# A change to a kernel

A Trainium2 kernel in raw Bass. Each change is traced through the code before it is run; then its result is given, and at the end why.

## The inputs

From the reference program:

~~~python
D_MODEL = 1024
BATCH = 1
SEQ = 256
DEPTH = 1
HEAD_DIM = 64
N_HEADS_MOBA = 8
N_HEADS_SB = 8
D_MOBA = N_HEADS_MOBA * HEAD_DIM
D_SB = N_HEADS_SB * HEAD_DIM
MOBA_BLOCK = 256
MOBA_TOP_K = 3
Q_CHUNK = 128
ROPE_THETA = 500000.0
ROPE_DIM = HEAD_DIM // 4
D_FF = 2816
FFN_RES = 0.5
EPS = 1e-6
D_IN = 3 * D_MOBA + 3 * D_SB + 2 * D_MODEL
NEG = -1e30
N_HEADS_FOX = 8
N_HEADS_DSA = 8
N_IDX_HEADS = 8
IDX_DIM = 64
TOPK_MAX = 256
Q_BLOCK = 128
N_BUCKETS = 32
MAX_DISTANCE = 128
NEG_INF = -1e30
FOX_W = N_HEADS_FOX * HEAD_DIM
DSA_W = N_HEADS_DSA * HEAD_DIM
IDX_Q_W = N_IDX_HEADS * IDX_DIM
IN_SPLITS = (FOX_W, FOX_W, FOX_W, N_HEADS_FOX,
             DSA_W, HEAD_DIM, HEAD_DIM,
             IDX_Q_W, IDX_DIM, N_IDX_HEADS,
             D_MODEL, D_MODEL)
IN_WIDTH = 3 * FOX_W + N_HEADS_FOX + DSA_W + 2 * HEAD_DIM + IDX_Q_W + IDX_DIM + N_IDX_HEADS + 2 * D_MODEL
_drawn_inputs = setup_inputs
def setup_inputs(seed=0):
    out = dict(first_inputs(seed))
    for name, value in second_inputs(seed + 1).items():
        if name != "x":
            out[name + "_2"] = value
    return out
def setup_inputs(seed=0):
    import zlib
    import numpy as np
    out = dict(_drawn_inputs(seed))
    spreads = {}
    factors = {'b_gate': 8.0,
     'ffn1_norm_2': 4.404,
     'mix_norm_2': 3.404,
     'b_forget_2': 41.151,
     'fox_q_norm_2': 8.0,
     'fox_k_norm_2': 8.0,
     'dsa_q_norm_2': 8.0,
     'dsa_k_norm_2': 8.0,
     'ffn2_norm_2': 7.235,
     'rel_bias_2': 3.108}
    for name, (base, spread) in spreads.items():
        noise = np.random.default_rng([zlib.crc32(name.encode()), seed]).standard_normal(out[name].shape)
        drawn = base * np.exp(spread * noise) if base else spread * noise
        out[name] = __import__('jax').numpy.asarray(drawn.astype(out[name].dtype))
    for name, factor in factors.items():
        out[name] = (out[name] * factor).astype(out[name].dtype)
    return out
~~~

## The kernel

This version passes the check below. Parts that the changes do not touch are left out, as marked.

~~~python
from contextlib import ExitStack
import concourse.bass as bass
from concourse import mybir
F32 = mybir.dt.float32
F32R = mybir.dt.float32r
I32 = mybir.dt.int32
ALU = mybir.AluOpType
ACT = mybir.ActivationFunctionType
AX_X = mybir.AxisListType.X
P = 128
SEQ = 256
DM = 1024
FF = 2816
HD = 64
NH = 8
HW = NH * HD
KC = DM // P
TT = SEQ // P
NB = 512
CH = 256
NCH = FF // CH
# ... lines 22 to 25 left out
SLOTS = 4
RAWS = 6
UNIT = 2048
# ... lines 29 to 33 left out
BASE = {}
# ... lines 35 to 40 left out
TILES = {"F0": 0, "M0": 4, "F1": 20, "F2": 23, "M1": 27, "F3": 43}
FIRST = {"F0": 1, "F1": 0, "F2": 1, "F3": 0}
# ... lines 43 to 48 left out
def steps_of(phase):
    b = BASE[phase]
    if phase[0] == "F":
        s = [[b + 2 * c, b + 2 * c + 1] for c in range(NCH)]
        d = b + 2 * NCH
        return s + [[u for u in (d + i, d + i + 1) if u < d + NCH] for i in range(0, NCH, 2)]
    return [[b + 2 * j, b + 2 * j + 1] for j in range(MIX_UNITS // 2)]
PHASES = ("F0", "M0", "F1", "F2", "M1", "F3")
STEPS = [(ph, i, us) for ph in PHASES for i, us in enumerate(steps_of(ph))]
def next_units(phase, i):
    n = next(k for k, s in enumerate(STEPS) if s[:2] == (phase, i)) + 1
# ... lines 60 to 66 stand in the diff
        out = [(10, "TR", ("qa", 0)), (11, "TR", ("ka", 0)), (12, "TR", ("qa", 1)), (14, "TR", ("ka", 1))]
        out += [(t, "SM", ("moba", h)) for h, t in enumerate((13, 15, 16, 17, 19, 20, 21, 22))]
        out += [(18, "TR", ("qb", 0)), (23, "TR", ("kb", 0)), (24, "TR", ("qb", 1)), (26, "TR", ("kb", 1))]
        out += [(t, "SB", ("sb", h)) for h, t in enumerate((25, 27, 28, 30, 31, 33, 34, 36))]
    else:
        out = [(6, "TR", ("iq", 0)), (7, "TR", ("iq", 1)), (9, "TR", ("ik", 0)), (12, "CU", ())]
        out += [(t, "IX", h) for h, t in enumerate((10, 10, 11, 11, 12, 13, 13, 14))]
        out += [(16, "TR", ("fq", 0)), (17, "TR", ("dk", 0)), (18, "TR", ("fq", 1))]
        out += [(19, "TR", ("fk", 0)), (20, "TR", ("fk", 1))]
        out += [(t, "SM", ("fox", h)) for h, t in enumerate((21, 22, 23, 24, 25, 26, 27, 28))]
# ... lines 77 to 81 left out
STACKED = ("qa", "kb", "iq", "fq", "dq")
# ... lines 83 to 92 left out
        for slot, kind, what in items_of(b):
# ... lines 94 to 123 left out
C_ID, C_CAUSAL, C_PAST, C_ONE, C_LE, C_GE, C_ALL = 0, 128, 512, 896, 1024, 1152, 1280
def build(nc, a, out):
    ctx = ExitStack()
    with ctx:
        def sb(name, shape, dt=F32):
            return ctx.enter_context(nc.sbuf_tensor(name, shape, dt))
        def sem(name):
            return ctx.enter_context(nc.semaphore(name))
        banks = ctx.enter_context(nc.psum_tensor("banks", [P, 8, NB], F32))
        bank = [banks[:, i, :] for i in range(8)]
        w_hi = [sb(f"w_hi{i}", [P, UNIT], F32R) for i in range(SLOTS)]
        landing = ExitStack()
        with landing:
            raw = [landing.enter_context(nc.sbuf_tensor(f"raw{i}", [P, UNIT], F32))[:] for i in range(RAWS)]
        w_lo = [sb(f"w_lo{i}", [P, UNIT], F32R) for i in range(RAWS)]
# ... lines 139 to 141 left out
        xT_hi, xT_lo = xT[:, :, 0, :], xT[:, :, 1, :]
# ... lines 143 to 147 left out
        with hid:
            hT_hi = hid.enter_context(nc.sbuf_tensor("hT_hi", [P, FF // P, SEQ], F32R))
            hT_lo = hid.enter_context(nc.sbuf_tensor("hT_lo", [P, FF // P, SEQ], F32R))
        mix = ctx.enter_context(ExitStack())
        def mb(name, shape, dt=F32):
            return mix.enter_context(nc.sbuf_tensor(name, shape, dt))
# ... lines 154 to 162 left out
        with split_soft:
            soft_hi, soft_lo = ([split_soft.enter_context(nc.sbuf_tensor(f"{n}{i}", [P, SC], F32R)) for i in range(2)]
# ... lines 165 to 209 left out
        half_rstd = mean_sq
# ... lines 211 to 225 left out
        pair_rows = [gate[:, i, DM + NB:2 * DM].rearrange("p (a s) -> p a s", a=2) for i in range(2)]
        onehot = gate[0:32, 1, 0:SC]
        gain_rows = gain[0][0:KC, 0:P]
        gain_cols = lgf[:, 0:KC]
        gain_zf = gate[:, 1, 0:DM]
        tri_ge = gate[:, 1, DM:DM + P]
        lag_rows = gate[0:NH, 1, SC:2 * SC]
        raw_in = [sem(f"raw_in{i}") for i in range(RAWS)]
        hi_done = sem("hi_done")
# ... lines 235 to 248 stand in the diff
        gained = sem("gained")
        x_turned = sem("x_turned")
        xT_hi_done = sem("xT_hi_done")
        xT_lo_done = sem("xT_lo_done")
# ... lines 253 to 328 left out
        stored = sem("stored")
        warm = hT_lo[:, 20:22, :]
        ident = const[:, C_ID:C_ID + P]
# ... lines 332 to 338 left out
        ffn_w = [("ffn1_w_gate", "ffn1_w_up", "ffn1_w_down"), ("ffn2_w_gate", "ffn2_w_up", "ffn2_w_down"),
# ... lines 340 to 348 left out
        Q_FFN = [(0, 0), (0, 1), (1, 0), (1, 1)]
# ... lines 350 to 356 left out
        def acc_bank(ph, tt, n):
            return bank[4 + 2 * tt + n] if ph[0] == "F" else bank[2 * n + tt]
# ... lines 359 to 362 left out
        def wait_quarter(eng, ph, q):
            if ph[0] == "F":
                if q < 3:
                    eng.wait_ge(tile_done, TILES[ph] + FIRST[ph] + q + 1)
                else:
                    eng.wait_ge(unit_used, BASE[ph] + FFN_UNITS)
            elif q % 2 == 0:
                eng.wait_ge(tile_done, TILES[ph] + PROJ + 4 + q // 2 + 1)
            else:
                eng.wait_ge(unit_used, BASE[ph] + MIX_UNITS - 2 + 2 * (q // 2))
        def wait_chunk(eng, ph, j, tt):
            if tt == 0:
                eng.wait_ge(tile_done, TILES[ph] + j + 1)
            else:
                eng.wait_ge(unit_used, BASE[ph] + 2 * j + 2)
        def gate_half(t):
            return t[:].rearrange("p (k n) -> p k n", k=4)[:, :, 0:CH]
        def up_half(t):
            return t[:].rearrange("p (k n) -> p k n", k=4)[:, :, CH:2 * CH]
# ... lines 382 to 412 left out
        def head_norm(eng, link, src, n):
# ... lines 414 to 416 left out
            while w > 1:
# ... lines 418 to 420 left out
                link(eng.tensor_tensor(dst4, rows4[:, :, :, 0:w], rows4[:, :, :, w:2 * w], ALU.add))
            link(rsqrt(eng, link, 1, hss_p[:, 0:TT * n], hss_p[:, 0:TT * n], TT * n, 1.0 / HD))
            for tt in range(TT):
                ins = eng.tensor_tensor(src[:, tt, :].rearrange("p (h d) -> p h d", d=HD),
                                        src[:, tt, :].rearrange("p (h d) -> p h d", d=HD),
                                        hss_p[:, tt * n:(tt + 1) * n].rearrange("p (h o) -> p h o", o=1)
                                        .to_broadcast([P, n, HD]), ALU.mult)
            return ins
        block = ctx.enter_context(nc.Block())
# ... lines 430 to 450 stand in the diff
                w = w.rearrange("(k p) n -> p k n", p=P)
                h = rows // 2
                for s in range(2):
                    put(u, slot[:, s * h:(s + 1) * h, :], w[:, r0 + s * h:r0 + (s + 1) * h, c0:c0 + width])
            def load_narrow(u, hf):
                free(u)
                slot = raw[u % RAWS][:, 0:4 * NW].rearrange("p (k n) -> p k n", k=4)
                w = a["w_in_2"].rearrange("(k p) n -> p k n", p=P)[:, 4 * hf:4 * hf + 4, :]
                put(u, slot[:, :, 0:8], w[:, :, 1536:1544])
# ... lines 460 to 476 stand in the diff
                        load_rows(a[ffn_w[f][2]], u0 + 2 * NCH + d, 2 * d, 2, 0, DM)
                    continue
                b = int(ph[1])
                w_in = a[("w_in", "w_in_2")[b]]
                for j in range(PROJ):
                    for hf in range(2):
                        if proj_at[b][j] is None:
                            load_narrow(u0 + 2 * j + hf, hf)
                        else:
                            load_rows(w_in, u0 + 2 * j + hf, 4 * hf, 4, proj_at[b][j], NB)
                for s in range(2):
                    for n in range(2):
                        load_rows(a[branch_w[b][s]], u0 + 20 + 2 * s + n, 0, 4, n * NB, NB)
# ... lines 490 to 500 stand in the diff
                for odd, r in ((0, slice(HD, P)), (1, slice(0, HD))):
                    for half in range(2):
# ... lines 503 to 510 stand in the diff
                               .rearrange("(p o) -> p o", o=1)).then_inc(pos_in, 16)
            for k in range(1, 8):
                m = nc.gpsimd.memset(freq[:, k:k + 1], INV_FREQ[k])
# ... lines 514 to 516 left out
            pool.wait_ge(hi_done, 4)
            pool.dma_start(const[:, P:C_ONE], a["consts"][:, P:C_ONE]).then_inc(const_in, 16)
            pool.dma_start(tri_le, a["consts"][:, C_LE:C_GE]).then_inc(const_in, 16)
            for m in range(1, 7):
                if m >= 2:
                    pool.wait_ge(gain_in, 16 * (m - 1))
                    pool.wait_ge(gained, 4 * (5 if m == 5 else m - 1))
                pool.dma_start(gain[m % 2][:], a[gains[m]].partition_broadcast(P)).then_inc(gain_in, 16)
                if m == 1:
# ... lines 526 to 530 left out
                    pool.wait_ge(unit_used, BASE["F0"] + FFN_UNITS)
# ... lines 532 to 538 left out
                if m == 5:
                    pool.wait_ge(unit_used, BASE["F2"] + FFN_UNITS)
# ... lines 541 to 582 left out
        def _(act):
# ... lines 584 to 601 left out
            def first_x_hi(j):
                act.wait_ge(x_turned, j + 1)
                for i in range(2):
                    k = 2 * j + i
                    ins = act.activation(xT_hi[:, k, :], bank[4 + j][:, i * SEQ:(i + 1) * SEQ], ACT.Copy,
                                         scale=gain_cols[:, k:k + 1])
                ins.then_inc(xT_hi_done, 1)
            def square(g, after):
                for tt in range(TT):
                    act.wait_ge(gained, after[tt])
# ... lines 612 to 625 left out
            def first_silu(ph):
                for tt in range(TT):
                    if tt == 0:
                        act.wait_ge(tile_done, TILES[ph] + 1)
                    else:
                        act.wait_ge(unit_used, BASE[ph] + 2)
# ... lines 632 to 634 left out
            def first_hidden_hi(ph):
                act.wait_ge(h_turned, FIRST_OF[ph] + 1)
                act.activation(hT_hi[:, 0:2, :], bank[2].rearrange("p (k t) -> p k t", k=2), ACT.Copy).then_inc(hT_hi_done, 1)
            def rstd_rows_in(ph):
                act.wait_ge(rows_mm, FFN_OF[ph] + 1)
                act.activation(rstd_rows, bank[3][:, 0:SEQ], ACT.Copy).then_inc(rows_copied, 1)
            def low(ph, c, p):
# ... lines 642 to 644 left out
                else:
                    act.wait_ge(unit_used, BASE[ph] + 2 * c + 2)
# ... lines 647 to 651 left out
                act.activation(low_part, banks[:, b:b + 2, SEQ:NB], ACT.Copy).then_inc(low_copied, 1)
# ... lines 653 to 657 left out
            def pair_round(ph, c, p):
                n = pairs_before(ph, c) + p
                act.wait_ge(pair_h, n + 1)
                act.activation(hT_hi[:, 2 * c + p, :], pair_rows[p][:, 0, :], ACT.Copy).then_inc(pair_hi, 1)
            def ffn(ph):
# ... lines 663 to 679 stand in the diff
                squares(ph)
                if ph != "F2":
                    split_hi(u0 + 3)
                if ph in FIRST_OF:
                    act.wait_ge(rstd_done, GAIN_OF[ph] + 1)
                    first_silu(ph)
                    split_hi(u0 + 4)
                    first_hidden_hi(ph)
                    split_hi(u0 + 5)
# ... lines 689 to 706 left out
                for s in range(NCH + 1, NCH + 6):
                    for u in next_units(ph, s):
                        split_hi(u)
                    if ph == "F0" and s == NCH + 1:
                        act.wait_ge(vrow_mm, 1)
                        act.activation(lag_rows, bank[1][0:NH, 0:SC], ACT.Copy).then_inc(vrow_sb, 1)
# ... lines 713 to 716 left out
            def mixer(b):
# ... lines 718 to 725 left out
                def evac(j, tts=(0, 1)):
# ... lines 727 to 732 left out
                    for tt in tts:
                        src = bank[2 * (j % 2) + tt]
                        wait_chunk(act, ph, j, tt)
                        if b == 0:
                            if j in (2, 5):
                                mv((v_a, v_b)[j // 3][:, tt, :], src[:], True)
                            else:
                                c0 = HW * (j % 3)
# ... lines 741 to 750 left out
                        else:
                            c0 = {0: 0, 2: 0, 3: 512, 5: 0}[j]
# ... lines 753 to 765 left out
                def turn(it):
                    name, half = it.what
                    act.wait_ge(scored, it.i + 1)
                    S = bank[4 + it.i % 2]
# ... lines 770 to 776 left out
                    dst = stat[half] if name in STACKED else twice[half]
                    for odd in range(2):
                        r = slice(HD * odd, HD * odd + HD)
                        src = S[r, :].rearrange("p (k t) -> p k t", k=2)
# ... lines 781 to 926 left out
        def _(dve):
# ... lines 928 to 932 left out
            def split_lo(u):
                n = 4 * NW if u in (NARROW, NARROW + 1) else UNIT
                dve.wait_ge(hi_done, u + 1)
                r = u % RAWS
                dve.tensor_tensor(w_lo[r][:, 0:n], raw[r][:, 0:n], w_hi[u % SLOTS][:, 0:n], ALU.subtract).then_inc(lo_done, 1)
            def residual(ph, q):
# ... lines 939 to 948 left out
                dve.tensor_tensor(xg[:, tt, c], x[:, tt, c], w, ALU.mult).then_inc(gained, 1)
            def turned_lo(ph, q):
                tt, n = quarters(ph)[q]
                dve.wait_ge(xT_hi_done, 4 * PREP_OF[ph] + q + 1)
                t = slice(tt * P, (tt + 1) * P)
                dve.tensor_tensor(xT_lo[:, 4 * n:4 * n + 4, t],
                                  bank[turn_banks(ph)[q]][:].rearrange("p (k t) -> p k t", k=4),
                                  xT_hi[:, 4 * n:4 * n + 4, t], ALU.subtract).then_inc(xT_lo_done, 1)
            def first_x_lo(j):
                dve.wait_ge(xT_hi_done, j + 1)
                for i in range(2):
                    k = 2 * j + i
                    ins = dve.scalar_tensor_tensor(xT_lo[:, k, :], bank[4 + j][:, i * SEQ:(i + 1) * SEQ],
                                                   gain_cols[:, k:k + 1], xT_hi[:, k, :], ALU.mult, ALU.subtract)
                ins.then_inc(xT_lo_done, 1)
            def seam(ph):
# ... lines 965 to 969 left out
                if ph == "F0":
                    dve.memset(warm[:, 0, 0:P].bitcast(F32), 0.0).then_inc(warm_set, 1)
                    dve.memset(ones, 1.0)
# ... lines 973 to 990 stand in the diff
                for what in order:
                    (residual if what[0] == "r" else turned_lo)(ph, int(what[1]))
            def rms(g):
                dve.wait_ge(squared, 2 * (g + 1))
                rsqrt(dve, link, 0, rstd[:, 2 * g:2 * g + 2], ss[:, 2 * g:2 * g + 2], 2, 1.0 / DM).then_inc(rstd_done, 1)
                dve.wait_ge(rstd_done, g + 1)
            def two_norms():
                r3, r4 = rstd[:, 6:8], rstd[:, 8:10]
                for tt in range(TT):
                    dve.wait_ge(squared, 6 + tt + 1)
                    dve.tensor_tensor(x[:, tt, :], x[:, tt, :], gain[1][:], ALU.mult).then_inc(gained, 2)
# ... lines 1002 to 1007 left out
                rsqrt(dve, link, 0, rstd[:, 6:10], ss[:, 6:10], 4, 1.0 / DM).then_inc(rstd_done, 1)
# ... lines 1009 to 1015 left out
            def first_hidden(ph):
                for tt in range(TT):
                    dve.wait_ge(silu_done, 2 * FIRST_OF[ph] + tt + 1)
                    dve.tensor_tensor(hs[tt], bank[tt][:, CH:2 * CH], gsil[tt], ALU.mult).then_inc(h_done, 1)
            def first_hidden_lo(ph):
                dve.wait_ge(hT_hi_done, FIRST_OF[ph] + 1)
                dve.tensor_tensor(hT_lo[:, 0:2, :], bank[2].rearrange("p (k t) -> p k t", k=2),
                                  hT_hi[:, 0:2, :], ALU.subtract).then_inc(hT_lo_done, 1)
# ... lines 1024 to 1031 left out
            def pair_sum(ph, c, p):
# ... lines 1033 to 1035 left out
                dve.tensor_tensor(pair_rows[p], banks[:, b:b + 2, 0:SEQ], low_part, ALU.add).then_inc(pair_summed, 1)
# ... lines 1037 to 1053 left out
            def ffn(ph):
                u0 = BASE[ph]
# ... lines 1056 to 1107 left out
            def mixer(b):
                ph = ("M0", "M1")[b]
                g = GAIN_OF[ph]
                u0 = BASE[ph]
# ... lines 1112 to 1131 left out
                def mean_heads(k):
                    c = norm_part(k)
                    rows = head_sums[:, c][:, 0:16].rearrange("p (t h) -> p t h", t=TT)
# ... lines 1135 to 1223 left out
                def sb_keep(it):
                    dve.wait_ge(softplus, it.sbs + 1)
                    k = it.m % 2
                    t, hi, lo = soft[k], soft_hi[k], soft_lo[k]
# ... lines 1228 to 1237 left out
                def accumulate(it):
                    h = it.what
                    dve.wait_ge(read_a, it.read)
                    for tt, c in ((0, slice(0, P)), (1, slice(P, SC))):
                        wt = ifw[:, 8 * tt + h:8 * tt + h + 1]
                        src = soft[it.ix % 2][:, c]
# ... lines 1244 to 1249 left out
                def top_round(k):
                    for tt, c in ((0, slice(0, P)), (1, slice(P, SC))):
                        src = index if k == 0 else work
# ... lines 1253 to 1271 left out
                def turn_rest(it):
# ... lines 1273 to 1276 left out
                    S = bank[4 + it.i % 2]
# ... lines 1278 to 1288 left out
                    for odd in range(2):
                        r, o = slice(HD * odd, HD * odd + HD), slice(HD * (1 - odd), HD * (1 - odd) + HD)
                        src = S[r, :].rearrange("p (k t) -> p k t", k=2)
# ... lines 1292 to 1294 left out
                        hi = (stat if name in STACKED else twice)[half][r, odd:4:2, :]
                        lo = stat[half][o, odd:4:2, :] if name in STACKED else rest[half][r, odd:4:2, :]
# ... lines 1297 to 1303 left out
                def merge(br, qs=range(4)):
                    for q in qs:
# ... lines 1306 to 1313 left out
                        dst = xg[:, tt, c] if br == 0 else gt
# ... lines 1315 to 1386 left out
                def merged_lo(q):
# ... lines 1388 to 1390 left out
                    dve.tensor_tensor(xT_lo[:, 4 * n:4 * n + 4, t],
                                      bank[4 + q][:].rearrange("p (k t) -> p k t", k=4),
                                      xT_hi[:, 4 * n:4 * n + 4, t], ALU.subtract).then_inc(mT_lo, 1)
# ... lines 1394 to 1400 left out
                split_lo(u0 + 26)
                split_lo(u0 + 27)
                for u in next_units(ph, 13):
                    split_lo(u)
            ffn("F0")
            mixer(0)
            ffn("F1")
# ... lines 1408 to 1424 stand in the diff
            def four(u, tt, dst, k0, first, last, n=NB, hi=xT_hi, lo=xT_lo):
                for k4 in range(4):
                    mh, ml = rows(u, n, k4, 0, n)
                    m = three(dst, lambda z, k=k0 + k4: z[:, k, tt * P:(tt + 1) * P], hi, lo, mh, ml,
                              first and k4 == 0, last and k4 == 3)
                return m
            def turn_x(ph, q):
                tt, n = quarters(ph)[q]
                pe.wait_ge(gained, 4 * (3 if ph == "F2" else GAIN_OF[ph]) + q + 1)
# ... lines 1434 to 1436 left out
                ins.then_inc(x_turned, 1)
# ... lines 1438 to 1441 left out
            def warm_up():
                pe.wait_ge(warm_set, 1)
                for _ in range(WARM[0]):
                    zeros()
                pe.wait_ge(ident_in, 16)
                pe.wait_ge(gain_row_in, 16)
# ... lines 1448 to 1499 stand in the diff
                for q in range(2, 4):
                    turn_x(ph, q)
                batch(0, 1)
                batch(1, 0)
                batch(1, 1)
            def pair_products(ph, c, hf, p, low):
                u, b = BASE[ph] + 2 * c + hf, pair_banks(c, p)
                for s in range(2):
                    for k4 in range(4):
                        k = 4 * hf + k4
                        mh, ml = rows(u, NB, k4, s * CH + p * P, P)
                        first = k == 0 and low == (c == 0)
                        if low:
                            m = pe.matmul(bank[b + s][:, 0:SEQ], ml, xT_hi[:, k, :], start=first, stop=False,
                                          skip_group_check=c == 0)
# ... lines 1515 to 1527 left out
            def pair_chunk(ph, c):
                u = BASE[ph] + 2 * c
                pe.wait_ge(lo_done, u + 1)
# ... lines 1531 to 1537 left out
                m.then_inc(unit_used, 1)
# ... lines 1539 to 1541 left out
            def pair_second(ph, c):
                pe.wait_ge(lo_done, BASE[ph] + 2 * c + 2)
# ... lines 1544 to 1548 left out
                pair_products(ph, c, 1, 1, False).then_inc(unit_used, 1)
            def first_chunk(ph, tt, hf):
                u = BASE[ph] + hf
                pe.wait_ge(lo_done, u + 1)
                pe.wait_ge(xT_lo_done, 4 * PREP_OF[ph] + quarters(ph).index((tt, hf)) + 1)
                m = four(u, tt, bank[tt][:], 4 * hf, hf == 0, hf == 1)
                if tt == 1:
                    m.then_inc(unit_used, 1)
                elif hf == 1:
                    m.then_inc(tile_done, 1)
            def first_pairs(ph):
                u, x0 = BASE[ph], 4 * PREP_OF[ph]
                turn_x(ph, 2)
                pe.wait_ge(lo_done, u + 1)
                pe.wait_ge(xT_hi_done, x0 + 2)
                pair_products(ph, 0, 0, 0, True)
                pe.wait_ge(xT_lo_done, x0 + 2)
# ... lines 1566 to 1568 left out
                pair_products(ph, 0, 0, 1, False).then_inc(unit_used, 1)
                pe.wait_ge(lo_done, u + 2)
                pe.wait_ge(xT_lo_done, x0 + 4)
# ... lines 1572 to 1574 left out
                pair_products(ph, 0, 1, 1, True).then_inc(unit_used, 1)
# ... lines 1576 to 1589 left out
            def ffn(ph):
# ... lines 1591 to 1596 left out
                for d in range(NCH):
                    u = BASE[ph] + 2 * NCH + d
                    pe.wait_ge(lo_done, u + 1)
                    if d < FIRST[ph]:
                        pe.wait_ge(hT_lo_done, FIRST_OF[ph] + 1)
                    else:
                        pe.wait_ge(pair_lo, pairs_before(ph, d) + 2)
                    if d == 0:
                        pe.wait_ge(pair_summed, pairs_before(ph, NCH - 1))
# ... lines 1606 to 1617 stand in the diff
                        pe.wait_ge(pair_summed, pairs_before(ph, NCH - 1) + 1)
                        pe.matmul(bank[1][0:NH, 0:SC], lgt[0:32, 0:NH], onehot, start=True, stop=True)\
                            .then_inc(vrow_mm, 1)
            def mixer(b):
                ph = ("M0", "M1")[b]
                u0 = BASE[ph]
# ... lines 1624 to 1633 left out
                def sum_rows(it):
                    pe.wait_ge(rows_ready, 3)
                    S = score_bank(it)
# ... lines 1637 to 1639 left out
                def turn(it):
# ... lines 1641 to 1654 left out
                    S = score_bank(it)
                    if name in ("dk", "ik"):
                        rows = dk_rows[:] if name == "dk" else xg[:, :, 640:768]
# ... lines 1658 to 1661 left out
                    c0 = {"qa": 0, "ka": 512, "qb": 0, "kb": 512, "iq": 0, "fq": 0, "fk": 512, "dq": 0}[name]
# ... lines 1663 to 1668 left out
                def operands(it):
                    kind, h = it.what if it.kind != "IX" else ("idx", it.what)
                    k, j = divmod(h, 4)
                    st = stat[k][:, j, :]
# ... lines 1673 to 1681 left out
                def scores(it):
# ... lines 1683 to 1685 left out
                    S = score_bank(it)
                    if it.kind == "SB":
                        st, m1, m2, both = operands(it)
# ... lines 1689 to 1692 left out
                    elif it.kind == "SM":
                        st, m1, m2, both = operands(it)
# ... lines 1695 to 1698 left out
                    else:
                        st, m1, m2 = operands(it)
# ... lines 1701 to 1723 left out
                def sb_sum(it):
# ... lines 1725 to 1728 left out
                    hi, lo = soft_hi[it.m % 2], soft_lo[it.m % 2]
# ... lines 1730 to 1733 left out
                def head_pair(it):
# ... lines 1735 to 1743 left out
                    pe.matmul(O0[:, P:SEQ], values(was, 1), w0[:, SEQ:SC], start=True, stop=False,
                              skip_group_check=True)
                    pe.matmul(O1, values(it, 0), w1[:, 0:SEQ], start=True, stop=False, skip_group_check=True)
                    pe.matmul(O0, values(was, 0), w0[:, 0:SEQ], start=False, stop=True, skip_group_check=True)
                    pe.matmul(O1[:, P:SEQ], values(it, 1), w1[:, SEQ:SC], start=False, stop=True,
                              skip_group_check=True).then_inc(head_out, 2)
# ... lines 1750 to 1767 left out
                def branch(br, q):
# ... lines 1769 to 1775 left out
                    for k4 in range(4):
                        if q == 0 and k4 % 2 == 0:
                            pe.wait_ge(y_lo, 4 * b + 2 * br + k4 // 2 + 1)
                        mh, ml = rows(u, NB, k4)
# ... lines 1780 to 1877 left out
~~~

## The check

Each version is built for the chip and then run in the instruction-level simulator with its race detector on. The run must end, and the outputs must be finite and agree with the reference within bounds. A version can fail by a data race, a semaphore race, a deadlock, NaN or inf, wrong values, a read of memory that it has not written, or a refusal by the build. The simulator fills memory that was never written with NaN and refuses most reads of bytes that still belong to an earlier tile. The race detector takes semaphore waits and drains, with what follows from them, as order. Queue order serves between TensorE's matmuls and transposes, except in the row-tile case below; on another engine it does not order a compute instruction's write after an earlier compute instruction's read, whatever the distance. It also counts as data races, when nothing orders them, two engines on one PSUM bank and 32-partition quadrant, reads included; two matmuls from different row tiles of one tiling mode into one bank and quadrant; and two Pool instructions in which different Q7 cores both read or both write the same 16 partitions, the cores being counted from each operand's start partition. A wait on an engine's compute instruction covers its earlier compute instructions. Most reads of SBUF or PSUM bytes last written under another tensor's name are refused, padding included.

## Change 1, to the kernel above

~~~diff
--- before.py
+++ after.py
@@ -60,7 +60,7 @@
     return STEPS[n][2] if n < len(STEPS) else []
 def landed(u):
     n = sum(DMAS + (v in (NARROW, NARROW + 1)) for v in range(u % RAWS, u + 1, RAWS))
-    return 16 * (n - (u % RAWS < 2))
+    return 16 * (n - (2 if u % RAWS == 0 else 0))
 Y_AT = [(37, 38, 40, 42), (37, 38, 40, 43)]
 def items_of(b):
     if b == 0:
@@ -235,14 +235,17 @@
         lo_done = sem("lo_done")
         unit_used = sem("unit_used")
         tile_done = sem("tile_done")
-        first_half = [sem("first_half0"), sem("first_half1")]
+        gate_in = [[sem(f"gate_in{u}{i}") for i in range(2)] for u in range(2)]
+        up_in = [sem("up_in0"), sem("up_in1")]
+        up_hi = sem("up_hi")
+        up_lo = sem("up_lo")
         gain_row_in = sem("gain_row_in")
         row_spread = sem("row_spread")
         gain_copied = sem("gain_copied")
         first_half_hi = [sem("first_half_hi0"), sem("first_half_hi1")]
         first_half_lo = sem("first_half_lo")
         warm_set = sem("warm_set")
-        x_in = [sem("x_in0"), sem("x_in1")]
+        x_in = [sem(f"x_in{j}") for j in range(4)]
         ident_in = sem("ident_in")
         const_in = sem("const_in")
         gain_in = sem("gain_in")
@@ -430,21 +433,25 @@
         MIX_IN = 16 * 10
         @block.sync
         def _(sp):
-            def load_x(n):
-                c = slice(n * NB, (n + 1) * NB)
-                sp.dma_start(x[:, :, c], a["x"][0].rearrange("(t p) d -> p t d", p=P)[:, :, c]).then_inc(x_in[n], 16)
+            def load_x(j):
+                c = slice(2 * j * P, 2 * (j + 1) * P)
+                sp.dma_start(x[:, :, c], a["x"][0].rearrange("(t p) d -> p t d", p=P)[:, :, c]).then_inc(x_in[j], 16)
+            def load_first(u, s, i, signal):
+                w = a[ffn_w[0][s]].rearrange("(k p) (c n) -> p k c n", p=P, n=CH)
+                k = 4 * u + 2 * i
+                sp.dma_start((gate_half, up_half)[s](raw[u])[:, 2 * i:2 * i + 2, :], w[:, k:k + 2, 0, :])\
+                    .then_inc(signal, 16)
             def free(u):
                 if u >= RAWS:
                     sp.wait_ge(unit_used, u - RAWS + 1)
-            def put(u, dst, src, signal=None):
-                sp.dma_start(dst, src).then_inc(signal or raw_in[u % RAWS], 16)
+            def put(u, dst, src):
+                sp.dma_start(dst, src).then_inc(raw_in[u % RAWS], 16)
             def load_gate_up(f, c, hf, u):
                 free(u)
                 slot = raw[u % RAWS].rearrange("p (k n) -> p k n", k=4)
                 for s in range(2):
                     w = a[ffn_w[f][s]].rearrange("(k p) (c n) -> p k c n", p=P, n=CH)
-                    put(u, slot[:, :, s * CH:(s + 1) * CH], w[:, 4 * hf:4 * hf + 4, c, :],
-                        first_half[u] if u < 2 and s == 0 else None)
+                    put(u, slot[:, :, s * CH:(s + 1) * CH], w[:, 4 * hf:4 * hf + 4, c, :])
             def load_rows(w, u, r0, rows, c0, width):
                 free(u)
                 slot = raw[u % RAWS][:, 0:rows * width].rearrange("p (k n) -> p k n", k=rows)
@@ -460,17 +467,22 @@
                 put(u, slot[:, :, 8:136], w[:, :, 2056:2184])
                 put(u, slot[:, :, 136:208], w[:, :, 2696:2768])
             sp.dma_start(ident, a["consts"][:, 0:P]).then_inc(ident_in, 16)
-            load_x(0)
+            for j in range(2):
+                load_x(j)
+                load_first(0, 0, j, gate_in[0][j])
+            for i in range(2):
+                load_first(0, 1, i, up_in[i])
+            for j in range(2, 4):
+                load_x(j)
+            for i in range(2):
+                load_first(1, 0, i, gate_in[1][i])
+            for i in range(2):
+                load_first(1, 1, i, raw_in[1])
             for ph in PHASES:
                 u0 = BASE[ph]
                 if ph[0] == "F":
                     f = FFN_OF[ph]
-                    for c in range(1):
-                        for hf in range(2):
-                            load_gate_up(f, c, hf, u0 + 2 * c + hf)
-                            if ph == "F0" and hf == 0:
-                                load_x(1)
-                    for c in range(1, NCH):
+                    for c in range(ph == "F0", NCH):
                         for hf in range(2):
                             load_gate_up(f, c, hf, u0 + 2 * c + hf)
                     for d in range(NCH):
@@ -490,11 +502,12 @@
                 for n in range(2):
                     for hf in range(2):
                         load_rows(a[out_w[b]], u0 + 24 + 2 * n + hf, 4 * hf, 4, n * NB, NB)
-            for q, (tt, n) in enumerate(Q_FFN):
+            parts = [(tt, n, 0, NB) for tt, n in Q_FFN[0:3]] + [(1, 1, 0, NB // 2), (1, 1, NB // 2, NB // 2)]
+            for q, (tt, n, c0, width) in enumerate(parts):
+                c = slice(n * NB + c0, n * NB + c0 + width)
                 sp.wait_ge(gained, 4 * 7 + q + 1)
-                sp.dma_start(out[0, tt * P:(tt + 1) * P, n * NB:(n + 1) * NB],
-                             x[:, tt, n * NB:(n + 1) * NB]).then_inc(stored, 16)
-            sp.wait_ge(stored, 16 * 4)
+                sp.dma_start(out[0, tt * P:(tt + 1) * P, c], x[:, tt, c]).then_inc(stored, 16)
+            sp.wait_ge(stored, 16 * 5)
         @block.gpsimd
         def _(pool):
             def zero_rest():
@@ -503,8 +516,8 @@
                         pool.memset(rest[half][r, odd:4:2, :].bitcast(F32), 0.0)
                     ins = pool.memset(dk_rest[r, odd, :].bitcast(F32), 0.0)
                 ins.then_inc(zeroed, 1)
-            for n in range(2):
-                pool.wait_ge(x_in[n], 16)
+            for j in range(4):
+                pool.wait_ge(x_in[j], 16)
             pool.memset(freq[:, 0:1], INV_FREQ[0]).then_inc(gained, 4)
             for t in range(TT):
                 pool.dma_start(posi[:, t:t + 1], a["positions"][0, t * P:(t + 1) * P]
@@ -663,17 +676,20 @@
                 u0 = BASE[ph]
                 if ph == "F0":
                     act.wait_ge(gain_copied, 1)
-                    for u in range(2):
-                        if u == 0:
-                            first_x_hi(0)
-                            first_x_hi(1)
-                        else:
-                            act.wait_ge(first_half[1], 16)
-                            act.activation(gate_half(w_hi[1]), gate_half(raw[1]), ACT.Copy).then_inc(first_half_hi[1], 1)
-                            first_x_hi(2)
-                            first_x_hi(3)
-                        act.wait_ge(raw_in[u], landed(u))
-                        act.activation(up_half(w_hi[u]), up_half(raw[u]), ACT.Copy).then_inc(hi_done, 1)
+                    first_x_hi(0)
+                    first_x_hi(1)
+                    for i in range(2):
+                        act.wait_ge(up_in[i], 16)
+                        act.activation(up_half(w_hi[0])[:, 2 * i:2 * i + 2, :], up_half(raw[0])[:, 2 * i:2 * i + 2, :],
+                                       ACT.Copy).then_inc(hi_done if i else up_hi, 1)
+                    first_x_hi(2)
+                    first_x_hi(3)
+                    for i in range(2):
+                        act.wait_ge(gate_in[1][i], 16)
+                        act.activation(gate_half(w_hi[1])[:, 2 * i:2 * i + 2, :], gate_half(raw[1])[:, 2 * i:2 * i + 2, :],
+                                       ACT.Copy).then_inc(first_half_hi[1], 1)
+                    act.wait_ge(raw_in[1], landed(1))
+                    act.activation(up_half(w_hi[1]), up_half(raw[1]), ACT.Copy).then_inc(hi_done, 1)
                 else:
                     turned_hi(ph, range(4))
                 split_hi(u0 + 2)
@@ -973,18 +989,29 @@
                     dve.wait_ge(row_spread, 1)
                     dve.tensor_copy(gain_cols, bank[2][:, 0:KC]).then_inc(gain_copied, 1)
                     dve.wait_ge(gain_copied, 1)
-                    for u in range(2):
-                        if u == 0:
-                            dve.wait_ge(first_half[0], 16)
-                            dve.tensor_copy(gate_half(w_hi[0]), gate_half(raw[0])).then_inc(first_half_hi[0], 1)
-                        dve.wait_ge(first_half_hi[u], 1)
-                        dve.tensor_tensor(gate_half(w_lo[u]), gate_half(raw[u]), gate_half(w_hi[u]), ALU.subtract)\
-                            .then_inc(first_half_lo, 1)
-                        first_x_lo(2 * u)
-                        first_x_lo(2 * u + 1)
-                        dve.wait_ge(hi_done, u + 1)
-                        dve.tensor_tensor(up_half(w_lo[u]), up_half(raw[u]), up_half(w_hi[u]), ALU.subtract)\
-                            .then_inc(lo_done, 1)
+                    def gate_lo(u, i):
+                        k = slice(2 * i, 2 * i + 2)
+                        dve.wait_ge(first_half_hi[u], i + 1)
+                        dve.tensor_tensor(gate_half(w_lo[u])[:, k, :], gate_half(raw[u])[:, k, :], gate_half(w_hi[u])[:, k, :],
+                                          ALU.subtract).then_inc(first_half_lo, 1)
+                    for i in range(2):
+                        k = slice(2 * i, 2 * i + 2)
+                        dve.wait_ge(gate_in[0][i], 16)
+                        dve.tensor_copy(gate_half(w_hi[0])[:, k, :], gate_half(raw[0])[:, k, :]).then_inc(first_half_hi[0], 1)
+                        gate_lo(0, i)
+                        first_x_lo(i)
+                    for i in range(2):
+                        k = slice(2 * i, 2 * i + 2)
+                        dve.wait_ge(hi_done if i else up_hi, 1)
+                        ins = dve.tensor_tensor(up_half(w_lo[0])[:, k, :], up_half(raw[0])[:, k, :], up_half(w_hi[0])[:, k, :],
+                                                ALU.subtract)
+                        ins.then_inc(lo_done if i else up_lo, 1)
+                    first_x_lo(2)
+                    first_x_lo(3)
+                    for i in range(2):
+                        gate_lo(1, i)
+                    dve.wait_ge(hi_done, 2)
+                    dve.tensor_tensor(up_half(w_lo[1]), up_half(raw[1]), up_half(w_hi[1]), ALU.subtract).then_inc(lo_done, 1)
                     return
                 order = ("r0", "r1", "r2", "l0", "l1", "r3", "l2", "l3") if quarters(ph) == Q_MIX else \
                         ("r0", "r1", "l0", "r2", "l1", "r3", "l2", "l3")
@@ -1408,17 +1435,23 @@
             ffn("F2")
             mixer(1)
             ffn("F3")
-            for q, (tt, n) in enumerate(Q_FFN):
-                c = slice(n * NB, (n + 1) * NB)
+            def last_residual(tt, n, c0, width):
+                c = slice(n * NB + c0, n * NB + c0 + width)
+                dve.scalar_tensor_tensor(x[:, tt, c], acc_bank("F3", tt, n)[:, c0:c0 + width], half_rstd[:, tt:tt + 1],
+                                         x[:, tt, c], ALU.mult, ALU.add).then_inc(gained, 1)
+            for q, (tt, n) in enumerate(Q_FFN[0:3]):
                 wait_quarter(dve, "F3", q)
-                dve.scalar_tensor_tensor(x[:, tt, c], acc_bank("F3", tt, n)[:], half_rstd[:, tt:tt + 1], x[:, tt, c],
-                                         ALU.mult, ALU.add).then_inc(gained, 1)
+                last_residual(tt, n, 0, NB)
+            dve.wait_ge(tile_done, TILES["F3"] + FIRST["F3"] + 4)
+            last_residual(1, 1, 0, NB // 2)
+            wait_quarter(dve, "F3", 3)
+            last_residual(1, 1, NB // 2, NB // 2)
         @block.tensor
         def _(pe):
-            def three(dst, st, hi, lo, mhi, mlo, start, stop):
-                pe.matmul(dst, st(hi), mhi, start=start, stop=False)
-                pe.matmul(dst, st(hi), mlo, start=False, stop=False)
-                return pe.matmul(dst, st(lo), mhi, start=False, stop=stop)
+            def three(dst, st, hi, lo, mhi, mlo, start, stop, beside=False):
+                pe.matmul(dst, st(hi), mhi, start=start, stop=False, skip_group_check=beside)
+                pe.matmul(dst, st(hi), mlo, start=False, stop=False, skip_group_check=beside)
+                return pe.matmul(dst, st(lo), mhi, start=False, stop=stop, skip_group_check=beside)
             def rows(u, width, k4, col=0, n=NB):
                 o = k4 * width + col
                 return w_hi[u % SLOTS][:, o:o + n], w_lo[u % RAWS][:, o:o + n]
@@ -1448,52 +1481,69 @@
                 pe.transpose(bank[2][:, 0:KC], gain_rows, ident[0:KC, 0:KC]).then_inc(row_spread, 1)
                 for _ in range(WARM[1]):
                     zeros()
-            def first_turn(n):
-                pe.wait_ge(x_in[n], 16)
-                for j in (2 * n, 2 * n + 1):
-                    for i in range(2):
-                        k = 2 * j + i
-                        for tt in range(TT):
-                            ins = pe.transpose(bank[4 + j][:, i * SEQ + tt * P:i * SEQ + (tt + 1) * P],
-                                               x[:, tt, k * P:(k + 1) * P], ident)
-                    ins.then_inc(x_turned, 1)
-            def first_columns(hf, s):
-                c = slice(s * CH, (s + 1) * CH)
-                for term in range(3):
-                    if term == 0 and s == 0:
-                        pe.wait_ge(first_half_hi[hf], 1)
-                    elif term == 0:
-                        pe.wait_ge(hi_done, hf + 1)
-                    elif term == 1 and s == 0:
-                        pe.wait_ge(first_half_lo, hf + 1)
-                    elif term == 1:
-                        pe.wait_ge(lo_done, hf + 1)
-                    for j in (2 * hf, 2 * hf + 1):
-                        if term == 0:
-                            pe.wait_ge(xT_hi_done, j + 1)
-                        if term == 2:
-                            pe.wait_ge(xT_lo_done, j + 1)
-                        for tt in range(TT):
-                            for k in (2 * j, 2 * j + 1):
-                                mh, ml = rows(hf, NB, k - 4 * hf, s * CH, CH)
-                                m = pe.matmul(bank[tt][:, c], (xT_lo if term == 2 else xT_hi)[:, k, tt * P:(tt + 1) * P],
-                                              ml if term == 1 else mh, start=k == 0 and s == 0 and term == 0,
-                                              stop=k == KC - 1 and s == 1 and term == 2)
-                            if hf == 1 and s == 1 and term == 2 and j == 3 and tt == 0:
-                                m.then_inc(tile_done, 1)
-                if s == 1:
-                    m.then_inc(unit_used, 1)
+            def first_turn(j):
+                pe.wait_ge(x_in[j], 16)
+                for i in range(2):
+                    k = 2 * j + i
+                    for tt in range(TT):
+                        ins = pe.transpose(bank[4 + j][:, i * SEQ + tt * P:i * SEQ + (tt + 1) * P],
+                                           x[:, tt, k * P:(k + 1) * P], ident)
+                ins.then_inc(x_turned, 1)
+            def first_term(u, s, i, term):
+                j = 2 * u + i
+                if term == 0:
+                    pe.wait_ge(xT_hi_done, j + 1)
+                    if s == 0:
+                        pe.wait_ge(first_half_hi[u], i + 1)
+                    elif u == 0 and i == 0:
+                        pe.wait_ge(up_hi, 1)
+                    else:
+                        pe.wait_ge(hi_done, u + 1)
+                elif term == 1:
+                    if s == 0:
+                        pe.wait_ge(first_half_lo, j + 1)
+                    elif u == 0 and i == 0:
+                        pe.wait_ge(up_lo, 1)
+                    else:
+                        pe.wait_ge(lo_done, u + 1)
+                else:
+                    pe.wait_ge(xT_lo_done, j + 1)
+                last = u == 1 and s == 1 and term == 2 and i == 1
+                for tt in range(TT):
+                    for k in (2 * j, 2 * j + 1):
+                        mh, ml = rows(u, NB, k - 4 * u, s * CH, CH)
+                        m = pe.matmul(bank[tt][:, s * CH:(s + 1) * CH],
+                                      (xT_lo if term == 2 else xT_hi)[:, k, tt * P:(tt + 1) * P],
+                                      ml if term == 1 else mh, start=k == 0 and s == 0 and term == 0,
+                                      stop=last and k == KC - 1)
+                    if last and tt == 0:
+                        m.then_inc(tile_done, 1)
+                return m
             def begin(ph, batch):
                 if ph == "F0":
                     warm_up()
                     first_turn(0)
                     for _ in range(WARM[2]):
                         zeros()
-                    first_columns(0, 0)
+                    first_term(0, 0, 0, 0)
                     first_turn(1)
-                    first_columns(0, 1)
-                    first_columns(1, 0)
-                    first_columns(1, 1)
+                    first_term(0, 0, 0, 1)
+                    first_term(0, 0, 0, 2)
+                    for term in range(3):
+                        first_term(0, 0, 1, term)
+                    first_term(0, 1, 0, 0)
+                    first_term(0, 1, 1, 0)
+                    first_turn(2)
+                    first_term(0, 1, 0, 1)
+                    first_term(0, 1, 1, 1)
+                    first_turn(3)
+                    first_term(0, 1, 0, 2)
+                    first_term(0, 1, 1, 2).then_inc(unit_used, 1)
+                    for s in range(2):
+                        for term in range(3):
+                            for i in range(2):
+                                m = first_term(1, s, i, term)
+                    m.then_inc(unit_used, 1)
                     return
                 turn_x(ph, 1)
                 batch(0, 0)
@@ -1606,12 +1656,17 @@
                     for q, (tt, n) in enumerate(Q_FFN):
                         if d == NCH - 1 and q == 3 and ph in NEXT:
                             turn_x(NEXT[ph], 0)
-                        for k in range(2):
-                            mh, ml = rows(u, DM, k, n * NB)
-                            m = three(acc_bank(ph, tt, n)[:], lambda z: z[:, 2 * d + k, tt * P:(tt + 1) * P],
-                                      hT_hi, hT_lo, mh, ml, d == 0 and k == 0, d == NCH - 1 and k == 1)
-                        if d == NCH - 1 and q < 3:
-                            m.then_inc(tile_done, 1)
+                        last = ph == "F3" and d == NCH - 1 and q == 3
+                        width = NB // 2 if last else NB
+                        for c0 in range(0, NB, width):
+                            for k in range(2):
+                                mh, ml = rows(u, DM, k, n * NB + c0, width)
+                                m = three(acc_bank(ph, tt, n)[:, c0:c0 + width],
+                                          lambda z: z[:, 2 * d + k, tt * P:(tt + 1) * P],
+                                          hT_hi, hT_lo, mh, ml, d == 0 and k == 0,
+                                          d == NCH - 1 and k == 1, c0 > 0)
+                            if d == NCH - 1 and (q < 3 or last and c0 == 0):
+                                m.then_inc(tile_done, 1)
                     m.then_inc(unit_used, 1)
                     if ph == "F0" and d == 1:
                         pe.wait_ge(table_in, 32)
~~~

### Trace

1. The hunks.
- `landed`: the deduction becomes 2 DMAs for slot 0, none for slot 1.
- New semaphores `gate_in[u][i]`, `up_in[i]`, `up_hi`, `up_lo`; `x_in` grows to four; `first_half` goes.
- SP: `load_x(j)` loads 256 columns; `load_first` loads two k rows of the gate or up half of `raw[0]`, `raw[1]`; `put` loses `signal`.
- SP: new order of first loads; F0's chunk loop starts at c = 1.
- SP: five stores of `out`, `stored` awaited at 80.
- Pool: waits on four `x_in`.
- ACT, F0: copies into `w_hi[0]`, `w_hi[1]` split by i.
- DVE, F0: `gate_lo` and split subtractions into `w_lo[0]`, `w_lo[1]`.
- DVE tail: `last_residual` reads `acc_bank("F3", 1, 1)` in two halves.
- PE: `three` gains `beside`; `first_turn(j)` into banks 4 to 7; `first_term` into banks 0, 1.
- PE: the last quarter of F3's last down unit runs in two column halves, with one more `tile_done`.

2. Does `landed` match the new DMAs? `load_gate_up` and `load_rows` each issue two `put`, so `DMAS` is 2. Slot 0: unit 0 signals only `gate_in[0][*]` and `up_in[*]`, so `raw_in[0]` gets nothing; `landed(0)` = 16·(2−2) = 0 and `landed(6)` = 16·(4−2) = 32, the two puts of unit 6. Slot 1: unit 1's gate rows go to `gate_in[1][i]`, and both `load_first(1, 1, i, raw_in[1])` add 16, total 32 = `landed(1)`. `landed(7)` = 64 after unit 7's two puts. The counts agree.

3. Two DMAs share `raw_in[1]`. Can a partial count meet the wait? `act.wait_ge(raw_in[1], landed(1))` asks for the full 32, and unit 7's puts sit behind `free(7)`, `sp.wait_ge(unit_used, 2)`, which PE raises only at the end of `begin`. Every other new semaphore takes a single DMA and is awaited at 16.

4. Indices of `load_first`: u = 1, i = 1 gives k = 6, source `w[:, 6:8, 0, :]`, shape [128, 2, 256], destination `gate_half(raw[1])[:, 2:4, :]`, also [128, 2, 256]. The eight calls cover k 0..7 for gate and up. `load_x(3)` is columns 768:1024, which `first_turn(3)` reads as k = 6, 7 after `pe.wait_ge(x_in[3], 16)`. `range(True, NCH)` starts at 1, so units 0 and 1 are loaded once.

5. ACT, in order: `xT_hi_done` 1, 2; `up_hi` 1; `hi_done` 1; `xT_hi_done` 3, 4; `first_half_hi[1]` 1, 2; `hi_done` 2; then `split_hi(2)` makes 3, as `split_lo(2)` expects with `u + 1`. Each copy into `w_hi` has its own DMA wait in front of it.

6. DVE, in order: for each i, copy of gate rows i after `gate_in[0][i]`, `first_half_hi[0]` i+1; `gate_lo(0, i)` waits for that count, which orders the same-engine read after write; `first_half_lo` i+1; `xT_lo_done` i+1; then `up_lo` 1; `lo_done` 1; `xT_lo_done` 3, 4; `first_half_lo` 3, 4; `lo_done` 2. DVE's reads of `raw` are ordered after the DMAs through ACT's increments. `first_term` with s = 0, term 1 waits `first_half_lo` at j+1: u = 1, i = 0 gives 3, the increment of `gate_lo(1, 0)`. Each semaphore has a single incrementing engine here.

7. Is there a cycle? PE: turn 0 feeds ACT `first_x_hi(0)`, which frees term (0,0,0,0). Turn 1 follows. Terms (0,0,0,1), (0,0,0,2) need DVE's `gate_lo(0,0)` and `first_x_lo(0)`, both reachable. (0,1,0,0) needs `up_hi`, (0,1,1,0) needs `hi_done` 1; ACT gives both before `first_x_hi(2)` waits for turn 2. (0,1,0,1) needs `up_lo`, (0,1,1,1) needs `lo_done` 1; DVE gives both before `first_x_lo(2)`. Turn 3 then frees `first_x_hi(3)`, the gate copies of unit 1 and the rest. Every wait is met by an earlier increment.

8. Banks 4 to 7 in F0: PE writes bank 4+j once; ACT reads it after `x_turned` j+1; DVE reads it after `xT_hi_done` j+1, attached to ACT's second read. Turn 2 writes bank 6 while banks 4 and 5 are read, different banks.

9. Accumulation in banks 0 and 1: `start` holds only for (0,0,0,0) at k = 0, once per tt, the first matmul into that bank. Columns 256:512 are first written by (0,1,0,0), find clear bits and overwrite, the idiom the Trainium skill, "PSUM — Partial Sum Buffer", gives for disjoint columns. All 24 terms (u, s, i, term) appear once. `tile_done` follows the last bank 0 write, `unit_used` 2 the last bank 1 write.

10. `tile_done` in F3: `TILES["F3"]` = 43, `FIRST["F3"]` = 0. Quarters 0, 1, 2 at d = 10 raise 44, 45, 46. Quarter 3 has `last` true, width 256; `(q < 3 or last and c0 == 0)` raises 47 after the c0 = 0 group. DVE waits for 43 + 0 + 4 = 47. The count is met, and F3 is the last phase, so no later offset shifts.

11. Does DVE's first-half read overlap PE's second-half writes? Quarter 3 is (tt, n) = (1, 1); `acc_bank` gives `bank[4 + 2 + 1]`, bank 7. PE, c0 = 0: six matmuls into `bank[7][:, 0:256]`, then `tile_done` 47. PE, c0 = 256: six matmuls into `bank[7][:, 256:512]`, with no wait inside the `for c0` loop, then `unit_used`. DVE: `dve.wait_ge(tile_done, ... + 4)`, then `last_residual(1, 1, 0, NB // 2)` reads `bank[7][:, 0:256]` on all 128 partitions. Its wait covers only the c0 = 0 group. `wait_quarter(dve, "F3", 3)`, the `unit_used` wait that covers the second group, comes after that read. PE never waits on `gained` between the halves. A bank is 512 fp32 columns, so both halves lie in one bank and all four quadrants. The Trainium skill, "PSUM — Partial Sum Buffer", states that two engines on one bank and quadrant collide even at disjoint columns, and the check counts this as a data race. `skip_group_check=beside` is a matmul argument and adds no wait between PE and DVE. The DVE read and the PE writes of bank 7 are unordered in both directions.

12. Values of the split: at d = 10 `start` is false, the bits were set over all 512 columns by d = 0..9, so each half accumulates. `rows(u, DM, k, n * NB + c0, width)` at k = 1, c0 = 256 gives offset 1792, end 2048 = `UNIT`, in range.

13. Stores: `gained` stands at 28 before the tail; five `last_residual` calls raise 29..33; SP waits 29..33 for parts in the same order, the fourth being columns 512:768 and the fifth 768:1024 of tt = 1. Five DMAs make 80. The body of the group check is not printed; `stop=True` in each half with `beside` true on the second is left unjudged.

14. Weighing. The F0 rework closes in counts, order and accumulation (steps 2 to 9), and the stores close (step 13). The one fault in the printed lines is step 11: bank 7 is read by DVE after `tile_done` 47 while PE's c0 = 256 matmuls write the same bank with no ordering, on every schedule since no wait links them. The forecast is a data race reported near the end of the run, a PSUM bank conflict between TensorE and VectorE.

Verdict before the run: it fails with a data race (chance of passing: 5 in 100).

### Result

The version failed with a data race.

~~~text
PsumBankConflict: PSUM bank conflict (core 0): DVE READ(banks) and the earlier PE WRITE(banks) both use PSUM bank 7, partitions 0-31, and nothing orders them: the earlier instruction is PE instruction #5764 and engine DVE is only synchronized with PE instructions through #5758.
Prior Instruction I-11298 :  PE Matmult out=[dt.float32@banks_set+3840:[[4096, 128], [1, 256]]] in=[dt.float32r@w_hi3_set+1792:[[2048, 128], [1, 256]], dt.float32r@hT_lo_set+5504:[[5632, 128], [1, 128]]] start_tensor_calc=False stop_tensor_calc=True tile_size=(128, 128) tile_position=(0, 0)  update:S[unit_used]++1
Current Instruction I-4765 : DVE TensorScalarPtr wait:S[tile_done]>=47 out=[dt.float32@x_set+1536:[[2048, 128], [1, 256]]] in=[dt.float32@banks_set+3584:[[4096, 128], [1, 256]], dt.float32@small_set+207:[[256, 128], [1, 1]], dt.float32@x_set+1536:[[2048, 128], [1, 256]]] op0=AluOpType.mult reverse0=False op1=AluOpType.add reverse1=False apply_transpose=False is_tensor_scalar_addr=False is_scalar_tensor_tensor=True is_tensor_tensor_scan=False negate_second_output=False  update:S[gained]++1
~~~

## Trying a fix

Step 11 found it: after `tile_done` 47 (PE #5758), DVE's 256-column read meets the `c0 = 256` writes through #5764 in bank 7. The repair needs PE to wait for `gained` 32 between the halves, since both halves' sums already sit in that bank.

~~~diff
--- before.py
+++ after.py
@@ -1660,4 +1660,6 @@
                         width = NB // 2 if last else NB
                         for c0 in range(0, NB, width):
+                            if c0 > 0:
+                                pe.wait_ge(gained, 4 * 7 + 4)
                             for k in range(2):
                                 mh, ml = rows(u, DM, k, n * NB + c0, width)
~~~

`gained` reaches 32 with DVE's first-half residual, so PE's second-half writes follow that read, and DVE's last read already waits for `unit_used`. That residual needs only `tile_done` 47, raised before the new wait, so no cycle arises. The split and its five stores remain. The new risk is a wrong `gained` total, but the stores use the same base of 28. The failed run had already reached the last matmul, so little is left to hide. Chance of passing: 95 in 100.

The patched version passed the check.

The run confirms that the wait for `gained` 32 orders DVE's first-half read before PE's second-half writes, and that counts and values hold in the simulator (not run on a chip). It cures the fault without spare order: the split, the extra `tile_done` and the five stores stay. It gives up the overlap of that DVE residual with the second half's matmuls. This wait was not the only possible repair, as the try's "needs" suggests: DVE could instead wait for `unit_used` before its first-half read, which would take back the early evacuation.

## Why change 1 failed

The rule comes from the Trainium skill, "PSUM — Partial Sum Buffer": two engines on one bank and quadrant collide even at disjoint columns. Before the change, `wait_quarter(dve, "F3", 3)` stood before the only read of this quarter and waited for the last matmul into its bank. On a chip an overlap would bring what that page reports: `PSUM_COLLISION`, status 1004, and wrong data for colliding reads.

The trace in hindsight. Step 11 decided it, and it holds: the message shows the bank and the unordered second half that it names. Three sentences elsewhere are too wide. Step 3 says that every other new semaphore takes a single DMA and is awaited at 16, while `up_hi` and `up_lo` take no DMA and are awaited at 1. Step 6 orders all of DVE's reads of `raw` through ACT's increments, while the gate rows of `raw[0]` are ordered by DVE's own waits on `gate_in[0][i]`. Step 8 says that PE writes bank 4+j once in F0, while one `first_turn(j)` makes four transposes into it and F0's down units accumulate in banks 4 to 7 later. Step 2 inferred `DMAS` = 2 from the two `put` calls, its definition being left out. Steps 5 and 13 rested on left-out lines: the body of `split_hi`, and `gained` standing at 28, taken from `4 * 7`. The patched version passed the check, so `stop=True` in both halves was accepted, the doubt of step 13. The patched version keeps the F0 rework and the five stores, and its pass agrees with steps 2 to 9 and 13.

To carry over. When a change splits a PSUM accumulator by columns so that evacuation starts early, work out which bank each part lies in, and check that the reader is ordered against every matmul into that bank and quadrant, not only those into its own columns: its wait covers them, or the later ones wait for the read.
